# Convolution module, two gated feed-forward blocks and ALiBi attention with RMS norms

A Trainium2 kernel in Tile, and a series of changes to it. Each change is traced through the code, then its result is given.

The kernel keeps 256 positions of a 2048-wide residual stream in `hT` and passes it through a gated depthwise-convolution module, a gated feed-forward block, causal attention with distance biases and a second feed-forward block. Weight blocks arrive in the order of the list `blocks`; `emit_block` loads each one and splits all but the native blocks into `hi` and `lo`, so that three reduced-precision products stand for one fp32 product, while `next_block` by default keeps two blocks ahead of use. In the convolution each of 16 units of `cT` sums 31 taps, divided among the tensor engine (through `diag`, in the last units), vector accumulation in PSUM, and scalar products added on GpSimd. Work that should trail a projection is queued with `later(n, fn)` and runs on the (n + 1)-th following `tick()`, so ticks fix the order in which the code issues it. Tile derives the semaphores from that order and gives each tag its fixed number of slots.

## The inputs

The reference program's inputs, by name, type and shape:

~~~text
x: float32 [1, 256, 2048]
a_norm_g: float32 [1, 2048]
conv_w1: float32 [1, 2048, 4096]
conv_b1: float32 [1, 4096]
conv_dw: float32 [1, 31, 2048]
conv_dw_b: float32 [1, 2048]
conv_ln_g: float32 [1, 2048]
conv_ln_b: float32 [1, 2048]
conv_w2: float32 [1, 2048, 2048]
conv_b2: float32 [1, 2048]
kv_norm_g: float32 [2048]
w_k: float32 [2048, 2048]
w_v: float32 [2048, 2048]
b_norm_g: float32 [1, 2048]
w_q: float32 [1, 2048, 2048]
w_o: float32 [1, 2048, 2048]
ffn_norm_g: float32 [2, 2048]
ffn_w_gate: float32 [2, 2048, 5632]
ffn_w_up: float32 [2, 2048, 5632]
ffn_w_down: float32 [2, 5632, 2048]
final_norm_g: float32 [2048]
~~~

## The kernel

This version passes the check below.

~~~python
from contextlib import ExitStack, nullcontext
import numpy as np
import concourse.bass as bass
import concourse.tile as tile
from concourse import mybir
from concourse._compat import with_exitstack
F32 = mybir.dt.float32
F32R = mybir.dt.float32r
AF = mybir.ActivationFunctionType
ALU = mybir.AluOpType
AX = mybir.AxisListType
PSUM = bass.MemoryType.PSUM
P = 128
D = 2048
S = 256
DT = D // P
F = 5632
FT = F // P
NH = 16
TAPS = 31
PAD = TAPS - 1
RMS_EPS = 1e-6
LN_EPS = 1e-5
SCALE = P ** -0.5
SLOPES = [2.0 ** (-8.0 * (h + 1) / NH) for h in range(NH)]
BRANCHES = ((128, 1), (512, 4), (2048, 16))
GK, NB = 4, 256
GKV, NBV = 2, 512
RAW, AHEAD = 4, 2
NATIVE = 4
TAPS_OF = [(6, 0)] * 14 + [(6, 6), (3, 16)]
_VEC = {}
_NV = 0
for _n, _w in (("a_g", DT), ("b1", 2 * DT), ("dw", DT * TAPS), ("dw_b", DT), ("ln_g", DT), ("ln_b", DT),
               ("b2", DT), ("kv_g", DT), ("b_g", DT), ("f0_g", DT), ("f1_g", DT), ("eps", 2)):
    _VEC[_n] = _NV
    _NV += _w
C_ONES, C_ID, C_DIST, C_CNT = 0, P, 2 * P, 5 * P
_NC = 8 * P
def _constants():
    c = np.zeros((P, _NC), np.float32)
    c[:, C_ONES:C_ONES + P] = 1.0 / D
    c[:, C_ID:C_ID + P] = np.eye(P, dtype=np.float32)
    p = np.arange(P)[:, None]
    k = np.arange(P)[None, :]
    for i, (qo, ko) in enumerate(((0, 0), (P, 0), (P, P))):
        dist = (p + qo) - (k + ko)
        cnt = np.zeros((P, P), np.float32)
        for window, dil in BRANCHES:
            cnt += (dist >= 0) & (dist % dil == 0) & (dist <= window)
        c[:, C_DIST + i * P:C_DIST + (i + 1) * P] = np.where(cnt > 0, dist, 1e30)
        c[:, C_CNT + i * P:C_CNT + (i + 1) * P] = cnt
    return c
FIRST, LINE = 16512, 512
def _up(n, k):
    return -(-n // k) * k
def _bc(ap, n):
    return ap.unsqueeze(1).broadcast_to([ap.shape[0], n, ap.shape[1]])
@with_exitstack
def trunk(ctx: ExitStack, tc: tile.TileContext, xT, vec, const, w1, w2, wk, wv, wq, wo, wg0, wu0, wd0, wg1, wu1, wd1, fing, out):
    nc = tc.nc
    fp = ctx.enter_context(tc.tile_pool(name="fp", bufs=1))
    vecs = fp.tile([P, _NV], F32, name="vecs")
    small = {n: [fp.tile([P, 8], F32, name=f"{n}{i}") for i in range(k)] for n, k in (("table", 2), ("rstdn", 1), ("den", 3), ("m", 2), ("ss", 2))}
    turn = dict.fromkeys(small, 0)
    used_b = _up(4 * _NV, 32) + 32 * sum(map(len, small.values()))
    fp.tile([P, (_up(FIRST + used_b, LINE) - FIRST - used_b) // 4], F32, name="fill")
    def little(name, n):
        i = turn[name]
        turn[name] = (i + 1) % len(small[name])
        return small[name][i][:, 0:n]
    cp = ctx.enter_context(tc.tile_pool(name="cp", bufs=1))
    rp = ctx.enter_context(tc.tile_pool(name="rp", bufs=1))
    wp = ctx.enter_context(tc.tile_pool(name="wp", bufs=1))
    sp = ctx.enter_context(tc.tile_pool(name="sp", bufs=2))
    cst = cp.tile([P, _NC], F32, name="cst")
    nc.scalar.dma_start(vecs[:, 0:3 * DT], vec[:, 0:3 * DT])
    ones = cst[:, C_ONES:C_ONES + P]
    ident = cst[:, C_ID:C_ID + P]
    rms_eps, ln_eps = (vecs[:, _VEC["eps"] + i:_VEC["eps"] + i + 1] for i in range(2))
    distm = cst[:, C_DIST:C_DIST + 3 * P]
    cnt = cst[:, C_CNT:C_CNT + 3 * P]
    def v(name, i, n=1):
        o = _VEC[name] + i
        return vecs[:, o:o + n]
    hT = rp.tile([P, DT, S], F32, name="hT")
    def new_x(pool, name, n=DT):
        return pool.tile([P, n, 2, S], F32R, name=name)
    blocks = []
    def plan(w, u, kt_n, gk=GK):
        blocks.extend((w, u, g, gk) for g in range(kt_n // gk))
    TURNS = ((0, 0), (1, 0), (0, 1), (1, 1), (0, 2), (0, 3), (1, 2), (1, 3))
    blocks.extend((w1, u, g, GK) for u, g in TURNS)
    for u in range(2, DT):
        plan(w1, u, DT)
    for g in range(DT // GK):
        blocks.extend((w2, u, g, GK) for u in range(2))
    for u in range(2, DT // 2):
        plan(w2, u, DT)
    for wg, wu, wd in ((wg0, wu0, wd0), (wg1, wu1, wd1)):
        for u in range(FT // 2):
            plan(wg, u, DT)
            plan(wu, u, DT)
        if wd is wd1:
            for c in range(D // NBV):
                plan(wd, c, FT, GKV)
        else:
            for u in range(DT // 2):
                plan(wd, u, FT)
            for c in range(D // NBV):
                plan(wv, c, DT, GKV)
            for w in (wk, wq, wo):
                for u in range(DT // 2):
                    plan(w, u, DT)
    ready = []
    used = [0]
    conv_pool = []
    def emit_block():
        i = len(ready)
        w, u, g, gk = blocks[i]
        shape = [P, gk, GK * NB // gk]
        native = NATIVE if g == 0 and (w is w1 or w is w2 and u < 2) else 0
        if native:
            raw = conv_pool[0].tile(shape, F32, name="rawn", bufs=2)
        else:
            raw = wp.tile(shape, F32, name="raw", bufs=RAW)
        hi = lo = None
        if native < gk:
            hi = wp.tile(shape, F32R, name="whi", bufs=AHEAD + 1)
            lo = wp.tile(shape, F32R, name="wlo", bufs=AHEAD + 1)
        src = w[u, g].rearrange("p (k n) -> p k n", k=gk)
        with_x = w is w1 and u == 0
        step = gk if not with_x else 1 if g == 0 else 2
        for s in range(0, gk, step):
            if with_x:
                load_x(GK * g + s, step)
            part = slice(s, s + step)
            nc.sync.dma_start(raw[:, part, :], src[:, part, :])
            part = slice(max(s, native), s + step)
            if part.start < part.stop:
                nc.scalar.copy(hi[:, part, :], raw[:, part, :])
                eng = nc.gpsimd if (w is w1 and u > 1) or (w is w2 and u < 2 and (u, g) in ((0, 1), (1, 1), (0, 2))) else nc.vector
                eng.tensor_tensor(out=lo[:, part, :], in0=raw[:, part, :], in1=hi[:, part, :].bitcast(F32), op=ALU.subtract)
        ready.append((raw, hi, lo))
        if with_x and g == DT // GK - 1:
            x_loaded()
    def next_block(w, u, g, ahead=AHEAD):
        i = used[0]
        used[0] += 1
        assert blocks[i][:3] == (w, u, g)
        while len(ready) < min(len(blocks), i + 1 + ahead):
            emit_block()
        return ready[i]
    queue = []
    def later(n, fn):
        queue.append([n, fn])
    def tick():
        for e in queue:
            e[0] -= 1
        for e in [e for e in queue if e[0] < 0]:
            queue.remove(e)
            e[1]()
    def flush():
        while queue:
            tick()
    one = ctx.enter_context(tc.tile_pool(name="one", bufs=1, space=PSUM))
    psum = []
    narrow_first = [False]
    def block(bk, x, hi, lo, tiles, kt_n):
        def wide():
            for kt, j, m, ws in tiles:
                nc.tensor.matmul(bk[:, m, :, :], hi[:, j, ws], x[:, kt, :, :], start=kt == 0, stop=kt == kt_n - 1 and m_last,
                                 skip_group_check=True)
        def narrow():
            for kt, j, m, ws in tiles:
                nc.tensor.matmul(bk[:, m, 0, :], lo[:, j, ws], x[:, kt, 0, :], start=False, stop=kt == kt_n - 1 and not m_last,
                                 skip_group_check=True)
        m_last = narrow_first[0] and tiles[0][0] > 0
        for fn in (narrow, wide) if m_last else (wide, narrow):
            fn()
        narrow_first[0] = not m_last
    def bank2():
        return psum[-1].tile([P, 2, 2, S], F32, name="pp", bufs=2)
    def aux(shape):
        return psum[-1].tile(shape, F32, name="aux", bufs=3 if len(psum) > 1 else 5)
    def project(w, u, kt_n, x):
        bk = bank2()
        for g in range(kt_n // GK):
            hi, lo = next_block(w, u, g)[1:]
            block(bk, x, hi, lo, [(g * GK + j, j, m, slice(m * P, (m + 1) * P)) for j in range(GK) for m in range(2)], kt_n)
            tick()
        return bk
    def project_mixed(w, units, x, xf):
        bks = [aux([P, 2, S]) if i else psum[-1].tile([P, 2, S], F32, name="pp", bufs=2) for i in range(len(units))]
        for u, g in TURNS if len(units) > 1 else [(0, g) for g in range(DT // GK)]:
            raw, hi, lo = next_block(w, units[u], g)
            for j in range(GK):
                kt = g * GK + j
                for m in range(2):
                    if kt < NATIVE:
                        passes = ((raw, xf[:, j, :]),)
                    else:
                        passes = ((hi, x[:, kt, 0, :]), (hi, x[:, kt, 1, :]), (lo, x[:, kt, 0, :]))
                    for i, (a, b) in enumerate(passes):
                        nc.tensor.matmul(bks[u][:, m, :], a[:, j, m * P:(m + 1) * P], b, start=kt == 0 and m == 0 and i == 0,
                                         stop=kt == DT - 1 and i == len(passes) - 1, skip_group_check=True)
            tick()
            if g == DT // GK - 1:
                yield bks[u]
    def project_pair(w, xf, x, bks):
        parts = [next_block(w, u, 0, 0)[0] for u in range(2)]
        for s in range(0, GK, 2):
            for bk, raw in zip(bks, parts):
                for kt in (s, s + 1):
                    for m in range(2):
                        nc.tensor.matmul(bk[:, m, 0, :], raw[:, kt, m * P:(m + 1) * P], xf[:, kt, :], start=kt == 0, stop=False,
                                         skip_group_check=True)
            yield
        for g in range(1, DT // GK):
            for u, bk in enumerate(bks):
                hi, lo = next_block(w, u, g, 0)[1:]
                tiles = [(g * GK + j, j, m, slice(m * P, (m + 1) * P)) for j in range(GK) for m in range(2)]
                for wide in ((True, False), (False, True))[u]:
                    for kt, j, m, ws in tiles:
                        if not wide:
                            nc.tensor.matmul(bk[:, m, 0, :], lo[:, j, ws], x[:, kt, 0, :], start=False, stop=False, skip_group_check=True)
                        else:
                            nc.tensor.matmul(bk[:, m, :, :], hi[:, j, ws], x[:, kt, :, :], start=False, stop=kt == DT - 1,
                                             skip_group_check=True)
                yield
    def project_nat(w, c, x, kt_n=DT, done=None):
        n = kt_n // GKV
        held = AHEAD + 1 if done else 0
        if done:
            outs = [aux([P, NBV]) for _ in range(2)]
        else:
            bk = bank2()
            outs = [bk[:, t, :, :].rearrange("p a b -> p (a b)") for t in range(2)]
        def tiles(hi, lo, g, j, t):
            kt = g * GKV + j
            o = outs[t]
            ts = slice(t * P, (t + 1) * P)
            nc.tensor.matmul(o, x[:, kt, 0, ts], hi[:, j, :], start=kt == 0, stop=False)
            nc.tensor.matmul(o, x[:, kt, 0, ts], lo[:, j, :], start=False, stop=False)
            nc.tensor.matmul(o, x[:, kt, 1, ts], hi[:, j, :], start=False, stop=kt == kt_n - 1)
        for g in range(n - held):
            hi, lo = next_block(w, c, g)[1:]
            for j in range(GKV):
                for t in range(2):
                    tiles(hi, lo, g, j, t)
            tick()
        last = []
        for t in range(2) if done else ():
            for g in range(n - held, n):
                if t == 0:
                    last.append(next_block(w, c, g)[1:])
                for j in range(GKV):
                    tiles(*last[g - n + held], g, j, t)
            done(t, outs[t])
        return outs
    def collect(bk, pool, name, bufs):
        t = pool.tile([P, 2, S], F32, name=name, bufs=bufs)
        nc.scalar.copy(t, bk[:, :, 1, :])
        nc.vector.tensor_tensor(out=t, in0=bk[:, :, 0, :], in1=t, op=ALU.add)
        return t
    def split_scaled(x, i, g):
        nc.scalar.activation(x[:, i, 0, :], hT[:, i, :], AF.Identity, scale=g)
        nc.vector.scalar_tensor_tensor(out=x[:, i, 1, :], in0=hT[:, i, :], scalar=g, in1=x[:, i, 0, :].bitcast(F32),
                                       op0=ALU.mult, op1=ALU.subtract)
    def table(func, ins):
        with tc.issue_after(ins):
            nc.scalar.activation(little("table", 1), ones[:, 0:1], func)
    class Norm:
        def __init__(self):
            self.acc = sp.tile([P, 2, S], F32, name="sqacc", bufs=2)
            self.n = 0
        def add(self, pair, square=nc.scalar, add=nc.gpsimd):
            sq = sp.tile([P, 2, S], F32, name="sq") if self.n else self.acc
            if square is nc.scalar:
                nc.scalar.activation(sq, pair, AF.Square)
            else:
                square.tensor_tensor(out=sq, in0=pair, in1=pair, op=ALU.mult)
            if self.n:
                add.tensor_tensor(out=self.acc, in0=self.acc, in1=sq, op=ALU.add)
            self.n += 1
        def rstd(self):
            st = aux([P, S])
            for i in range(2):
                nc.tensor.matmul(st, ones, self.acc[:, i, :], start=i == 0, stop=i == 1)
            r = sp.tile([P, S], F32, name="rstd")
            nc.scalar.activation(r, st, AF.Sqrt, bias=rms_eps)
            nc.vector.reciprocal(r, r)
            self.r = r
        def rstd_nat(self):
            st = aux([P, 2])
            for t in range(2):
                for i in range(2):
                    nc.tensor.matmul(st[:, t:t + 1], self.acc[:, i, t * P:(t + 1) * P], ones[:, 0:1], start=i == 0, stop=i == 1)
            r = little("rstdn", 2)
            nc.scalar.activation(r, st, AF.Sqrt, bias=rms_eps)
            nc.vector.reciprocal(r, r)
            self.rn = r
    def residual(bk, u, bias, norm):
        h2 = hT[:, 2 * u:2 * u + 2, :]
        if bias is None:
            nc.vector.tensor_tensor(out=h2, in0=bk[:, :, 0, :], in1=h2, op=ALU.add)
        else:
            for i in range(2):
                nc.vector.scalar_tensor_tensor(out=h2[:, i, :], in0=bk[:, i, 0, :], scalar=v(bias, 2 * u + i), in1=h2[:, i, :],
                                               op0=ALU.add, op1=ALU.add)
        nc.vector.tensor_tensor(out=h2, in0=bk[:, :, 1, :], in1=h2, op=ALU.add)
        norm.add(h2)
    def out_proj(w, kt_n, x, bias, g, first=()):
        nx = new_x(rp, "x")
        norm = Norm()
        for u in range(DT // 2):
            residual(first[u] if u < len(first) else project(w, u, kt_n, x), u, bias, norm)
            for i in (2 * u, 2 * u + 1):
                split_scaled(nx, i, v(g, i))
        return nx, norm
    x = new_x(rp, "x")
    norm = Norm()
    with tc.tile_pool(name="cv", bufs=1) as cv, tc.tile_pool(name="cvu", bufs=1) as cvu:
        conv_psum = ExitStack()
        psum.append(conv_psum.enter_context(tc.tile_pool(name="psc", bufs=1, space=PSUM)))
        conv_pool.append(cv)
        cT = cv.tile([P, DT, S], F32, name="cT")
        xf = cv.tile([P, NATIVE, S], F32, name="xf")
        diag = cv.tile([P, sum(n for _, n in TAPS_OF), P], F32, name="diag", tag="z")
        up = cvu.tile([P, DT, PAD + S], F32, name="up")
        nc.gpsimd.memset(up[:, :, 0:PAD], 0.0)
        warm = little("table", 1)
        nc.scalar.activation(warm, up[:, 0, 0:1], AF.Identity)
        def load_x(kt, n):
            nc.sync.dma_start(hT[:, kt:kt + n, :], xT[:, kt:kt + n, :])
            for j in range(kt, kt + n):
                if j < NATIVE:
                    nc.vector.tensor_scalar(out=xf[:, j, :], in0=hT[:, j, :], scalar1=v("a_g", j), scalar2=None, op0=ALU.mult)
                else:
                    split_scaled(x, j, v("a_g", j))
        def x_loaded():
            nc.sync.dma_start(cst, const)
            nc.sync.dma_start(vecs[:, 3 * DT:], vec[:, 3 * DT:])
            for j in range(0, DT, 2):
                norm.add(hT[:, j:j + 2, :], *((nc.gpsimd, nc.gpsimd) if j < 4 else (nc.scalar, nc.vector)))
        shift = None
        def glu(bk, j):
            nc.vector.tensor_tensor(out=bk, in0=bk, in1=_bc(norm.r, 2), op=ALU.mult)
            gate = cv.tile([P, S], F32, name="gate", bufs=2)
            sigmoid = nc.scalar.activation(gate, bk[:, 0, :], AF.Sigmoid, bias=v("b1", DT + j))
            nc.vector.scalar_tensor_tensor(out=up[:, j, PAD:], in0=bk[:, 1, :], scalar=v("b1", j), in1=gate, op0=ALU.add, op1=ALU.mult)
            return sigmoid.ins
        on_diag = [(j, k) for j in range(DT) for k in range(TAPS_OF[j][1])]
        n_diag = len(on_diag)
        def set_diag(i):
            j, k = on_diag[i]
            nc.scalar.activation(diag[:, i, :], ident, AF.Copy, scale=v("dw", j * TAPS + k))
        def conv(j):
            n_pool, n_pe = TAPS_OF[j]
            n_vec = TAPS - n_pool - n_pe
            acc = [aux([P, S]) for _ in range(3 if j == DT - 1 else 2)]
            pe_acc = acc[-1]
            begun = n_pe > 0 and j < DT - 1
            parts = []
            leaves = 0
            def tap(k):
                return up[:, j, k:k + S], v("dw", j * TAPS + k)
            def on_pe():
                for k in range(n_pe):
                    nc.tensor.matmul(pe_acc, diag[:, on_diag.index((j, k)), :], tap(k)[0], start=k == 0, stop=k == n_pe - 1)
            def on_vector(k, i):
                win, w = tap(k)
                if i < 2 and not (i and begun):
                    nc.scalar.activation(acc[i], win, AF.Copy, scale=w)
                else:
                    nc.vector.scalar_tensor_tensor(out=acc[i % 2], in0=win, scalar=w, in1=acc[i % 2], op0=ALU.mult, op1=ALU.add)
            def products(lo, hi):
                for k in range(lo, hi):
                    if k % 4 == 0:
                        parts.append(cv.tile([P, 4, S], F32, name="prod", bufs=3))
                    dst = parts[-1][:, k % 4, :]
                    if k == n_pool:
                        nc.scalar.activation(dst, shift, AF.Copy, scale=-1.0)
                    else:
                        win, w = tap(TAPS - n_pool + k)
                        if k == 0:
                            i = nc.scalar.activation(dst, win, AF.Identity, scale=w, bias=v("dw_b", j))
                        else:
                            i = nc.scalar.activation(dst, win, AF.Copy, scale=w)
                        last_product[:] = [i.ins]
            def step(n):
                if n == 0:
                    nonlocal leaves
                    leaves = n_pool + (shift is not None)
                if n == 0 and n_pe:
                    on_pe()
                vector = [i for i in range(n_vec) if i * 4 // n_vec == n]
                if j == DT - 1:
                    for i in vector:
                        on_vector(n_pe + i, i)
                if n < 2:
                    products(*((0, 4) if n == 0 else (4, leaves)))
                if j < DT - 1:
                    for i in vector:
                        on_vector(n_pe + i, i)
                a = parts[0]
                if n == 2:
                    for q in range(4, leaves, 4):
                        m = min(4, leaves - q)
                        nc.gpsimd.tensor_tensor(out=a[:, 0:m, :], in0=a[:, 0:m, :], in1=parts[q // 4][:, 0:m, :], op=ALU.add)
                    for m in (2, 1):
                        nc.gpsimd.tensor_tensor(out=a[:, 0:m, :], in0=a[:, 0:m, :], in1=a[:, m:2 * m, :], op=ALU.add)
                if n == 3:
                    for i, b in enumerate(acc):
                        nc.vector.tensor_tensor(out=cT[:, j, :], in0=b, in1=cT[:, j, :] if i else a[:, 0, :], op=ALU.add)
            return step
        def set_shift():
            nonlocal shift
            st = aux([P, S])
            nc.tensor.matmul(st, ones, cT[:, 0, :], start=True, stop=True)
            shift = cv.tile([P, S], F32, name="shift")
            nc.scalar.activation(shift, st, AF.Copy, scale=float(DT))
        last_product = []
        st = one.tile([P, 2, S], F32, name="st", tag="one")
        left = []
        sqa = []
        def stats(j):
            if j in (0, DT - 3, DT - 2, DT - 1):
                sq = cv.tile([P, S], F32, name=f"sq{j}", bufs=1)
                nc.scalar.activation(sq, cT[:, j, :], AF.Square)
                if j == 0:
                    sqa.append(sq)
            else:
                sq = cv.tile([P, S], F32, name="sq", bufs=2)
                nc.scalar.activation(sq, cT[:, j, :], AF.Square)
                nc.gpsimd.tensor_tensor(out=sqa[0], in0=sqa[0], in1=sq, op=ALU.add)
            nc.tensor.matmul(st[:, 0, :], ones, cT[:, j, :], start=j == 0, stop=j == DT - 1, skip_group_check=True)
            if j == DT - 3:
                nc.tensor.matmul(st[:, 1, :], ones, sqa[0], start=False, stop=False, skip_group_check=True)
            if j >= DT - 3:
                nc.tensor.matmul(st[:, 1, :], ones, sq, start=False, stop=j == DT - 1, skip_group_check=True)
        for j in range(DT):
            if j != 1:
                product = project_mixed(w1, (j, j + 1) if j == 0 else (j,), x, xf)
            bk = next(product)
            if j == 0:
                norm.rstd()
                later(6, set_shift)
                later(8, lambda: nc.gpsimd.tensor_tensor(out=cT[:, 0:2, :], in0=cT[:, 0:2, :], in1=_bc(shift, 2), op=ALU.subtract))
            with tc.high_priority() if j != 1 else nullcontext():
                sigmoid = glu(bk, j)
            step = conv(j)
            for n in range(4):
                later(n, lambda step=step, n=n: step(n))
            if 4 <= j < 13:
                with tc.issue_after(sigmoid):
                    for k in range((j - 4) * n_diag // 9, (j - 3) * n_diag // 9):
                        set_diag(k)
            if j < DT - 3:
                later(12, lambda j=j: stats(j))
            else:
                left.append(j)
        flush()
        table(AF.Sqrt, last_product[-1])
        for _ in range(3):
            emit_block()
        for j in left:
            stats(j)
        conv_psum.close()
        psum.append(ctx.enter_context(tc.tile_pool(name="ps", bufs=1, space=PSUM)))
        z = cv.tile([P, DT, 2, S], F32R, name="z", tag="z")
        bks = [bank2(), bank2()]
        pair = project_pair(w2, cT, z, bks)
        with tc.manual_schedule(engines={mybir.EngineType.Activation, mybir.EngineType.DVE, mybir.EngineType.Pool}):
            mu = cv.tile([P, S], F32, name="mu")
            rl = sp.tile([P, S], F32, name="rstd")
            groups = [(0, 1), (1, 1)] + [(j, 2) for j in range(2, DT, 2)]
            def centred(j, n, eng, m):
                c2 = cT[:, j:j + n, :]
                eng.tensor_tensor(out=c2, in0=c2, in1=_bc(m, n), op=ALU.subtract)
            def scaled(j, n):
                c2 = cT[:, j:j + n, :]
                nc.vector.tensor_tensor(out=c2, in0=c2, in1=_bc(st[:, 1, :], n), op=ALU.mult)
                for q in range(j, j + n):
                    nc.scalar.activation(cT[:, q, :], cT[:, q, :], AF.Silu, bias=v("ln_b", q), scale=v("ln_g", q))
            def parted(j, n):
                nc.vector.tensor_copy(z[:, j:j + n, 0, :], cT[:, j:j + n, :])
                nc.vector.tensor_tensor(out=z[:, j:j + n, 1, :], in0=cT[:, j:j + n, :], in1=z[:, j:j + n, 0, :].bitcast(F32), op=ALU.subtract)
            nc.scalar.activation(rl, st[:, 0, :], AF.Square)
            nc.scalar.copy(mu, st[:, 0, :])
            centred(*groups[0], nc.vector, st[:, 0, :])
            nc.vector.tensor_tensor(out=rl, in0=st[:, 1, :], in1=rl, op=ALU.subtract)
            nc.scalar.activation(rl, rl, AF.Sqrt, bias=ln_eps)
            centred(*groups[1], nc.vector, st[:, 0, :])
            for j, n in groups[5:]:
                centred(j, n, nc.gpsimd, mu)
            nc.vector.reciprocal(st[:, 1, :], rl)
            for i, (j, n) in enumerate(groups):
                if 2 <= i < 5:
                    centred(j, n, nc.vector, st[:, 0, :])
                scaled(j, n)
                if j in (1, 2):
                    next(pair)
                if j >= 8:
                    parted(j - 4, 2)
                if j == 10:
                    next(pair)
                    next(pair)
            emit_block()
            parted(12, 2)
            next(pair)
            parted(14, 2)
            next(pair)
            emit_block()
            emit_block()
            next(pair)
            next(pair)
            parted(0, 2)
            parted(2, 2)
        x, norm = out_proj(w2, DT, z, "b2", "f0_g", bks)
    silu = []
    def ffn_hidden(ff, wg, wu, x, norm):
        hid = new_x(ff, "hid", FT)
        for u in range(FT // 2):
            if u == 0:
                later(1, norm.rstd)
            bg = project(wg, u, DT, x)
            t = collect(bg, ff, "t", 4)
            nc.gpsimd.tensor_tensor(out=t, in0=t, in1=_bc(norm.r, 2), op=ALU.mult)
            silu.append(nc.scalar.activation(t, t, AF.Silu).ins)
            nc.gpsimd.tensor_tensor(out=t, in0=t, in1=_bc(norm.r, 2), op=ALU.mult)
            o = collect(project(wu, u, DT, x), ff, "t", 4)
            nc.vector.tensor_tensor(out=o, in0=o, in1=t, op=ALU.mult)
            nc.scalar.copy(hid[:, 2 * u:2 * u + 2, 0, :], o)
            nc.gpsimd.tensor_tensor(out=hid[:, 2 * u:2 * u + 2, 1, :], in0=o, in1=hid[:, 2 * u:2 * u + 2, 0, :].bitcast(F32),
                                    op=ALU.subtract)
        return hid
    with tc.tile_pool(name="ff", bufs=1) as ff:
        x, norm = out_proj(wd0, FT, ffn_hidden(ff, wg0, wu0, x, norm), None, "kv_g")
    with tc.tile_pool(name="at", bufs=1) as ap:
        vn = ap.tile([P, 2, D], F32, name="vn")
        kT = ap.tile([P, DT, S], F32, name="kT")
        o = new_x(ap, "o")
        def head(h, q):
            e = ap.tile([P, 3 * P], F32, name="e", bufs=3)
            den = little("den", 2)
            pT = ap.tile([P, 3, P], F32, name="pT", bufs=2)
            halves = ((0, slice(0, P)), (1, slice(P, 3 * P)))
            def weights():
                sc = aux([P, 3 * P])
                nc.tensor.matmul(sc[:, 0:P], q[:, 0:P], kT[:, h, 0:P], start=True, stop=True)
                nc.tensor.matmul(sc[:, P:3 * P], q[:, P:S], kT[:, h, :], start=True, stop=True)
                nc.vector.scalar_tensor_tensor(out=e, in0=distm, scalar=-SLOPES[h] / SCALE, in1=sc, op0=ALU.mult, op1=ALU.add)
                m = little("m", 2)
                for t, sl in halves:
                    nc.vector.tensor_reduce(out=m[:, t:t + 1], in_=e[:, sl], axis=AX.X, op=ALU.max)
                nc.vector.tensor_scalar(out=m, in0=m, scalar1=-SCALE, scalar2=None, op0=ALU.mult)
                for t, sl in halves:
                    nc.scalar.activation(e[:, sl], e[:, sl], AF.Exp, bias=m[:, t:t + 1], scale=SCALE)
                for t, sl in halves:
                    nc.vector.scalar_tensor_tensor(out=e[:, sl], in0=e[:, sl], scalar=1.0, in1=cnt[:, sl], op0=ALU.mult,
                                                   op1=ALU.mult, accum_out=den[:, t:t + 1])
                nc.vector.reciprocal(den, den)
                for t, sl in halves:
                    nc.scalar.activation(e[:, sl], e[:, sl], AF.Identity, scale=den[:, t:t + 1])
            def transpose():
                pt = one.tile([P, 3, P], F32, name="pt", tag="one")
                for a in range(3):
                    nc.tensor.transpose(pt[:, a, :], e[:, a * P:(a + 1) * P], ident)
                nc.scalar.copy(pT, pt)
            def values():
                po = aux([P, S])
                nc.tensor.matmul(po, vn[:, 0, h * P:(h + 1) * P], pT[:, 0:2, :], start=True, stop=False)
                nc.tensor.matmul(po[:, P:S], vn[:, 1, h * P:(h + 1) * P], pT[:, 2, :], start=False, stop=True)
                nc.scalar.copy(o[:, h, 0, :], po)
                nc.vector.tensor_tensor(out=o[:, h, 1, :], in0=po, in1=o[:, h, 0, :].bitcast(F32), op=ALU.subtract)
            for n, fn in zip((1, 3, 4) if h < NH - 2 else (0, 1, 2), (weights, transpose, values)):
                later(n, fn)
        later(1, norm.rstd)
        later(1, norm.rstd_nat)
        for c in range(D // NBV):
            bk = project_nat(wv, c, x)
            for t in range(2):
                nc.scalar.activation(vn[:, t, c * NBV:(c + 1) * NBV], bk[t], AF.Identity,
                                     scale=norm.rn[:, t:t + 1])
        for u in range(DT // 2):
            if u == DT // 2 - 1:
                for j in range(DT):
                    later(j // GK, lambda j=j: split_scaled(x, j, v("b_g", j)))
            t = collect(project(wk, u, DT, x), ap, "t", 3)
            nc.gpsimd.tensor_tensor(out=kT[:, 2 * u:2 * u + 2, :], in0=t, in1=_bc(norm.r, 2), op=ALU.mult)
        for u in range(DT // 2):
            qT = collect(project(wq, u, DT, x), ap, "t", 3)
            nc.vector.tensor_tensor(out=qT, in0=qT, in1=_bc(norm.r, 2), op=ALU.mult)
            for i in range(2):
                head(2 * u + i, qT[:, i, :])
        x, norm = out_proj(wo, DT, o, None, "f1_g")
    with tc.tile_pool(name="ff", bufs=1) as ff:
        hid = ffn_hidden(ff, wg1, wu1, x, norm)
        table(AF.Sqrt, silu[-1])
        both = new_x(rp, "x").bitcast(F32).rearrange("p t a s -> p (t a s)").rearrange("p (i t n) -> p i t n", i=2, t=2)
        hn, on = both[:, 0, :, :], both[:, 1, :, :]
        ss = [little("ss", 8) for t in range(2)]
        gain = []
        for c in range(D // NBV):
            gain.append(ff.tile([P, 2, S], F32, name="t", bufs=4).rearrange("p a b -> p (a b)"))
            nc.scalar.dma_start(gain[c], fing[:, c * NBV:(c + 1) * NBV])
        def turn_over(i, t):
            pt = aux([P, 4, P])
            for a in range(4):
                nc.tensor.transpose(pt[:, a, :], hT[:, 4 * i + a, t * P:(t + 1) * P], ident)
            nc.scalar.copy(hn[:, t, 4 * i * P:4 * (i + 1) * P], pt.rearrange("p a b -> p (a b)"))
        for i in range(DT // 4):
            for t in range(2):
                later(2 * i + t, lambda i=i, t=t: turn_over(i, t))
        def add(c, t, p):
            cs = slice(c * NBV, (c + 1) * NBV)
            nc.vector.tensor_tensor(out=hn[:, t, cs], in0=p, in1=hn[:, t, cs], op=ALU.add)
            nc.vector.scalar_tensor_tensor(out=on[:, t, cs], in0=hn[:, t, cs], scalar=1.0, in1=hn[:, t, cs], op0=ALU.mult, op1=ALU.mult,
                                           accum_out=ss[t][:, c:c + 1])
            if c < D // NBV - 1:
                nc.gpsimd.tensor_tensor(out=on[:, t, cs], in0=hn[:, t, cs], in1=gain[c], op=ALU.mult)
        for c in range(D // NBV - 1):
            bk = project_nat(wd1, c, hid, FT)
            for t in range(2):
                add(c, t, bk[t])
        for t in range(2):
            r = ss[t][:, 4:5]
            nc.vector.tensor_reduce(out=r, in_=ss[t][:, 0:3], axis=AX.X, op=ALU.add)
            nc.vector.tensor_scalar(out=r, in0=r, scalar1=1.0 / D, scalar2=RMS_EPS, op0=ALU.mult, op1=ALU.add)
        def done(t, p):
            c = D // NBV - 1
            add(c, t, p)
            r = ss[t][:, 5:6]
            nc.scalar.activation(r, ss[t][:, c:c + 1], AF.Sqrt, scale=1.0 / D, bias=ss[t][:, 4:5])
            nc.vector.reciprocal(r, r)
            for i, eng in ((0, nc.scalar), (2, nc.vector), (1, nc.scalar), (3, nc.vector)):
                cs = slice(i * NBV, (i + 1) * NBV)
                if i == c:
                    nc.vector.scalar_tensor_tensor(out=on[:, t, cs], in0=hn[:, t, cs], scalar=r, in1=gain[c], op0=ALU.mult, op1=ALU.mult)
                elif eng is nc.scalar:
                    nc.scalar.activation(on[:, t, cs], on[:, t, cs], AF.Identity, scale=r)
                else:
                    nc.vector.tensor_scalar(out=on[:, t, cs], in0=on[:, t, cs], scalar1=r, scalar2=None, op0=ALU.mult)
                (nc.scalar if eng is nc.scalar else nc.sync).dma_start(out[t, :, cs], on[:, t, cs])
        project_nat(wd1, D // NBV - 1, hid, FT, done)
def _rows(a):
    return np.ascontiguousarray(a.reshape(-1, P).T)
def _blocks(w, gk=GK, nb=NB):
    k, n = w.shape
    b = w.reshape(k // (gk * P), gk, P, n // nb, nb).transpose(3, 0, 2, 1, 4)
    return np.ascontiguousarray(b).reshape(n // nb, k // (gk * P), P, gk * nb)
def _layout(x, a_norm_g, conv_w1, conv_b1, conv_dw, conv_dw_b, conv_ln_g, conv_ln_b, conv_w2, conv_b2, kv_norm_g,
            w_k, w_v, b_norm_g, w_q, w_o, ffn_norm_g, ffn_w_gate, ffn_w_up, ffn_w_down, final_norm_g):
    dw = conv_dw[0].reshape(TAPS, DT, P).transpose(2, 1, 0).reshape(P, DT * TAPS)
    parts = [_rows(a_norm_g[0]), _rows(conv_b1[0]), dw, _rows(conv_dw_b[0]), _rows(conv_ln_g[0]), _rows(conv_ln_b[0]),
             _rows(conv_b2[0]), _rows(kv_norm_g), _rows(b_norm_g[0]), _rows(ffn_norm_g[0]), _rows(ffn_norm_g[1]),
             np.broadcast_to(np.float32([RMS_EPS, LN_EPS]), (P, 2))]
    w1 = conv_w1[0].reshape(D, 2, DT, P)[:, ::-1].transpose(0, 2, 1, 3).reshape(D, 2 * D)
    return {
        "xT": np.ascontiguousarray(x[0].T.reshape(DT, P, S).transpose(1, 0, 2)),
        "vec": np.ascontiguousarray(np.concatenate(parts, axis=1)),
        "const": _constants(),
        "w1": _blocks(w1), "w2": _blocks(conv_w2[0]), "wk": _blocks(w_k), "wv": _blocks(w_v, GKV, NBV), "wq": _blocks(w_q[0]),
        "wo": _blocks(w_o[0]),
        "wg0": _blocks(ffn_w_gate[0]), "wu0": _blocks(ffn_w_up[0]), "wd0": _blocks(ffn_w_down[0]),
        "wg1": _blocks(ffn_w_gate[1]), "wu1": _blocks(ffn_w_up[1]), "wd1": _blocks(ffn_w_down[1], GKV, NBV),
        "fing": np.ascontiguousarray(np.broadcast_to(final_norm_g, (P, D))),
    }
def kernel(**inputs):
    import concourse.bacc as bacc
    from concourse.bass_utils import run_bass_kernel_spmd
    arrays = _layout(**{n: np.asarray(a) for n, a in inputs.items()})
    nc = bacc.Bacc("TRN2", target_bir_lowering=False, num_devices=1)
    args = [nc.dram_tensor(n, a.shape, mybir.dt.from_np(a.dtype), kind="ExternalInput").ap() for n, a in arrays.items()]
    o = nc.dram_tensor("out", (2, P, D), F32, kind="ExternalOutput").ap()
    with tile.TileContext(nc) as tc:
        trunk(tc, *args, o)
    r = run_bass_kernel_spmd(nc, [arrays], core_ids=[0])
    got = r.results[0]["out"]
    return np.ascontiguousarray(got).reshape(1, S, D)
~~~

## The check

Each version is built for the chip and then run in the instruction-level simulator with its race detector on. The run must end, and the outputs must be finite and agree with the reference within bounds. A version can fail by a data race (a PSUM bank conflict among them), a semaphore race, a deadlock, NaN or inf, wrong values, a read of memory that it has not written, or a refusal by the build. The simulator fills memory that was never written with NaN and refuses most reads of bytes that still belong to an earlier tile. Tile gives a tile its slot at its first write; tiles of one tag take their slots in the order in which the code first writes them, while other ready work may be reordered; a deadlock over slots is found when the kernel is built.

## Change 1, to the kernel above

~~~diff
--- before.py
+++ after.py
@@ -28,7 +28,7 @@
 GKV, NBV = 2, 512
 RAW, AHEAD = 4, 2
 NATIVE = 4
-TAPS_OF = [(6, 0)] * 14 + [(6, 6), (3, 16)]
+TAPS_OF = [(6, 0)] * 13 + [(6, 6), (6, 10), (3, 16)]
 _VEC = {}
 _NV = 0
 for _n, _w in (("a_g", DT), ("b1", 2 * DT), ("dw", DT * TAPS), ("dw_b", DT), ("ln_g", DT), ("ln_b", DT),
@@ -446,8 +446,8 @@
             if j == 0:
                 norm.rstd()
                 later(6, set_shift)
-                later(8, lambda: nc.gpsimd.tensor_tensor(out=cT[:, 0:2, :], in0=cT[:, 0:2, :], in1=_bc(shift, 2), op=ALU.subtract))
-            with tc.high_priority() if j != 1 else nullcontext():
+                later(8, lambda: nc.gpsimd.tensor_tensor(out=cT[:, 0:3, :], in0=cT[:, 0:3, :], in1=_bc(shift, 3), op=ALU.subtract))
+            with tc.high_priority():
                 sigmoid = glu(bk, j)
             step = conv(j)
             for n in range(4):
~~~

The change gives units 13 and 14 six and ten taps on the tensor engine, widens the deferred subtraction of `shift` from two units of `cT` to three, and runs every `glu` at high priority. Two things are to be checked: whether `diag` holds every entry that `on_pe` reads for unit 13, and whether `cT[:, 2, :]` is written, without `shift` already in it, before the deferred subtraction.

`TAPS_OF` gives units 13, 14 and 15 tensor-engine taps of 6, 10 and 16, so `on_diag` has 32 entries. The calls of `set_diag` for j from 4 to 12 run through index 31, since 9 * 32 // 9 is 32. Unit 13 owns indices 0 to 5, set at j = 4 and 5, and its `on_pe` is issued in iteration 14. `diag` is complete there.

Ticks are counted from the first `yield`. Iteration 1 resumes the generator for ticks 1 and 2, and iteration 2 gives ticks 3 to 6. Only then are the four steps of unit 2 queued, for ticks 7 to 10. The subtraction, `later(8, ...)` from iteration 0, runs on tick 9, while `step(3)`, the first writer of `cT[:, 2, :]`, runs on tick 10. The GpSimd instruction with `in0=cT[:, 0:3, :]` therefore reads a third unit that nothing has written.

Unit 2 also has `-shift` among its own seven leaves, because `set_shift` precedes its `step(0)` on tick 7. On a chip `step(3)` would overwrite the garbage harmlessly; the simulator refuses the read.

Verdict: it reads memory that it has not written, or goes out of bounds.

Result: the version read memory that it had not written, or went out of bounds.

~~~text
RuntimeError: Attempt to read data for sbuf tensor cT_99 (id: 21) accessed memory that's partially uninitialized
~~~

## Change 2, to the kernel above

~~~diff
--- before.py
+++ after.py
@@ -28,7 +28,7 @@
 GKV, NBV = 2, 512
 RAW, AHEAD = 4, 2
 NATIVE = 4
-TAPS_OF = [(6, 0)] * 14 + [(6, 6), (3, 16)]
+TAPS_OF = [(6, 0)] * 13 + [(6, 6), (6, 10), (3, 16)]
 _VEC = {}
 _NV = 0
 for _n, _w in (("a_g", DT), ("b1", 2 * DT), ("dw", DT * TAPS), ("dw_b", DT), ("ln_g", DT), ("ln_b", DT),
@@ -205,8 +205,7 @@
                         nc.tensor.matmul(bks[u][:, m, :], a[:, j, m * P:(m + 1) * P], b, start=kt == 0 and m == 0 and i == 0,
                                          stop=kt == DT - 1 and i == len(passes) - 1, skip_group_check=True)
             tick()
-            if g == DT // GK - 1:
-                yield bks[u]
+        return bks
     def project_pair(w, xf, x, bks):
         parts = [next_block(w, u, 0, 0)[0] for u in range(2)]
         for s in range(0, GK, 2):
@@ -440,14 +439,14 @@
             if j >= DT - 3:
                 nc.tensor.matmul(st[:, 1, :], ones, sq, start=False, stop=j == DT - 1, skip_group_check=True)
         for j in range(DT):
-            if j != 1:
-                product = project_mixed(w1, (j, j + 1) if j == 0 else (j,), x, xf)
-            bk = next(product)
+            if j == 0:
+                first = project_mixed(w1, (0, 1), x, xf)
+            bk = first[j] if j < 2 else project_mixed(w1, (j,), x, xf)[0]
             if j == 0:
                 norm.rstd()
                 later(6, set_shift)
-                later(8, lambda: nc.gpsimd.tensor_tensor(out=cT[:, 0:2, :], in0=cT[:, 0:2, :], in1=_bc(shift, 2), op=ALU.subtract))
-            with tc.high_priority() if j != 1 else nullcontext():
+                later(8, lambda: nc.gpsimd.tensor_tensor(out=cT[:, 0:3, :], in0=cT[:, 0:3, :], in1=_bc(shift, 3), op=ALU.subtract))
+            with tc.high_priority():
                 sigmoid = glu(bk, j)
             step = conv(j)
             for n in range(4):
~~~

The change makes `project_mixed` return both banks after all eight turns, redistributes the tensor-engine taps, and subtracts `shift` from three units of `cT` at once. Two things are to be checked: whether `cT[:, 2, :]` is complete and free of `shift` when the deferred subtraction reads it, and whether the three slots of `prod` suffice with the steps of units 0 and 1 on the same ticks.

The first `project_mixed` spends its eight ticks before anything is queued, and iteration 1 takes `first[1]` without a tick. Counted from there, iteration 2 gives ticks 1 to 4, which run the four steps of units 0 and 1 together. Unit 2's steps fall on ticks 5 to 8, `set_shift` on tick 7 and the subtraction on tick 9. Unit 2's `step(0)` on tick 5 finds `shift` still None, so `leaves` is 6 and holds no `-shift`; its `step(3)` finishes `cT[:, 2, :]` on tick 8. Unit 3 starts on tick 9 with seven leaves. Every unit loses `shift` once.

Each of units 0 and 1 writes one `prod` tile on tick 1 and one on tick 2, in the order A0, A1, B0, B1. Three slots hold the first three. B1 waits for a release by unit 0: GpSimd's last read of B0 in `step(2)`, or vector's read of A0 in `step(3)`. Those instructions need only A0, B0 and unit 0's accumulators, whose scalar writes are issued on tick 1. None needs B1, so no circle forms.

Verdict: it passes the check.

Result: the version passed the check.

## Change 3, on top of change 2

~~~diff
--- before.py
+++ after.py
@@ -28,7 +28,7 @@
 GKV, NBV = 2, 512
 RAW, AHEAD = 4, 2
 NATIVE = 4
-TAPS_OF = [(6, 0)] * 13 + [(6, 6), (6, 10), (3, 16)]
+TAPS_OF = [(6, 0)] * 14 + [(6, 10), (3, 16)]
 _VEC = {}
 _NV = 0
 for _n, _w in (("a_g", DT), ("b1", 2 * DT), ("dw", DT * TAPS), ("dw_b", DT), ("ln_g", DT), ("ln_b", DT),
@@ -89,8 +89,8 @@
     blocks = []
     def plan(w, u, kt_n, gk=GK):
         blocks.extend((w, u, g, gk) for g in range(kt_n // gk))
-    TURNS = ((0, 0), (1, 0), (0, 1), (1, 1), (0, 2), (0, 3), (1, 2), (1, 3))
-    blocks.extend((w1, u, g, GK) for u, g in TURNS)
+    for g in range(DT // GK):
+        blocks.extend((w1, u, g, GK) for u in range(2))
     for u in range(2, DT):
         plan(w1, u, DT)
     for g in range(DT // GK):
@@ -192,19 +192,20 @@
         return bk
     def project_mixed(w, units, x, xf):
         bks = [aux([P, 2, S]) if i else psum[-1].tile([P, 2, S], F32, name="pp", bufs=2) for i in range(len(units))]
-        for u, g in TURNS if len(units) > 1 else [(0, g) for g in range(DT // GK)]:
-            raw, hi, lo = next_block(w, units[u], g)
-            for j in range(GK):
-                kt = g * GK + j
-                for m in range(2):
-                    if kt < NATIVE:
-                        passes = ((raw, xf[:, j, :]),)
-                    else:
-                        passes = ((hi, x[:, kt, 0, :]), (hi, x[:, kt, 1, :]), (lo, x[:, kt, 0, :]))
-                    for i, (a, b) in enumerate(passes):
-                        nc.tensor.matmul(bks[u][:, m, :], a[:, j, m * P:(m + 1) * P], b, start=kt == 0 and m == 0 and i == 0,
-                                         stop=kt == DT - 1 and i == len(passes) - 1, skip_group_check=True)
-            tick()
+        for g in range(DT // GK):
+            for u, bk in zip(units, bks):
+                raw, hi, lo = next_block(w, u, g)
+                for j in range(GK):
+                    kt = g * GK + j
+                    for m in range(2):
+                        if kt < NATIVE:
+                            passes = ((raw, xf[:, j, :]),)
+                        else:
+                            passes = ((hi, x[:, kt, 0, :]), (hi, x[:, kt, 1, :]), (lo, x[:, kt, 0, :]))
+                        for i, (a, b) in enumerate(passes):
+                            nc.tensor.matmul(bk[:, m, :], a[:, j, m * P:(m + 1) * P], b, start=kt == 0 and m == 0 and i == 0,
+                                             stop=kt == DT - 1 and i == len(passes) - 1, skip_group_check=True)
+                tick()
         return bks
     def project_pair(w, xf, x, bks):
         parts = [next_block(w, u, 0, 0)[0] for u in range(2)]
~~~

The change replaces `TURNS` by strict alternation of the first two units of `w1` in both the plan and `project_mixed`, and leaves ten tensor-engine taps on unit 14 and none on unit 13. Two things are to be checked: whether `blocks` lists the blocks in the order in which `next_block` asks for them, and whether each `x[:, kt]` is loaded before the first matmul that reads it.

The plan appends `(w1, 0, g)` and `(w1, 1, g)` for g from 0 to 3, so block (u, g) has index 2g + u. `project_mixed` loops over g outside and `zip(units, bks)` inside, asking for (0, 0), (1, 0), (0, 1) and so on to (1, 3). The assertion in `next_block` compares equal at all eight calls. A single later unit asks for g = 0 to 3, exactly what `plan(w1, u, DT)` lists.

`emit_block` calls `load_x` whenever `w is w1 and u == 0`: four single loads at g = 0, two double loads at each later g. Block (0, g) has index 2g, and `next_block` emits through index i + 2 before it returns, so the loads of units 4g to 4g + 3 are issued before the matmuls of call 2g, the first that read them. Block (0, 3), index 6, is already emitted at call 4. For `kt < NATIVE` the matmuls read `raw` and `xf`, which `emit_block` and its `load_x` have filled by then.

Alternation does not mix sums: unit 0 accumulates in a `pp` bank and unit 1 in an `aux` bank, each with one `start`.

Verdict: it passes the check.

Result: the version passed the check.

## Change 4, to the kernel above

~~~diff
--- before.py
+++ after.py
@@ -26,7 +26,7 @@
 BRANCHES = ((128, 1), (512, 4), (2048, 16))
 GK, NB = 4, 256
 GKV, NBV = 2, 512
-RAW, AHEAD = 4, 2
+RAW, AHEAD = 3, 2
 NATIVE = 4
 TAPS_OF = [(6, 0)] * 14 + [(6, 6), (3, 16)]
 _VEC = {}
@@ -126,8 +126,8 @@
             raw = wp.tile(shape, F32, name="raw", bufs=RAW)
         hi = lo = None
         if native < gk:
-            hi = wp.tile(shape, F32R, name="whi", bufs=AHEAD + 1)
-            lo = wp.tile(shape, F32R, name="wlo", bufs=AHEAD + 1)
+            hi = wp.tile(shape, F32R, name="whi", bufs=AHEAD + 2)
+            lo = wp.tile(shape, F32R, name="wlo", bufs=AHEAD + 2)
         src = w[u, g].rearrange("p (k n) -> p k n", k=gk)
         with_x = w is w1 and u == 0
         step = gk if not with_x else 1 if g == 0 else 2
@@ -166,29 +166,32 @@
     one = ctx.enter_context(tc.tile_pool(name="one", bufs=1, space=PSUM))
     psum = []
     narrow_first = [False]
-    def block(bk, x, hi, lo, tiles, kt_n):
+    def group(bk, x, parts, kt, kt_n):
+        tiles = [(kt + i * GK + j, hi[:, j, m * P:(m + 1) * P], lo[:, j, m * P:(m + 1) * P], m) for i, (hi, lo) in enumerate(parts)
+                 for j in range(GK) for m in range(2)]
+        turned = narrow_first[0] and kt > 0
         def wide():
-            for kt, j, m, ws in tiles:
-                nc.tensor.matmul(bk[:, m, :, :], hi[:, j, ws], x[:, kt, :, :], start=kt == 0, stop=kt == kt_n - 1 and m_last,
-                                 skip_group_check=True)
+            for k, hi, _, m in tiles:
+                nc.tensor.matmul(bk[:, m, :, :], hi, x[:, k, :, :], start=k == 0, stop=k == kt_n - 1 and turned, skip_group_check=True)
         def narrow():
-            for kt, j, m, ws in tiles:
-                nc.tensor.matmul(bk[:, m, 0, :], lo[:, j, ws], x[:, kt, 0, :], start=False, stop=kt == kt_n - 1 and not m_last,
-                                 skip_group_check=True)
-        m_last = narrow_first[0] and tiles[0][0] > 0
-        for fn in (narrow, wide) if m_last else (wide, narrow):
+            for k, _, lo, m in tiles:
+                nc.tensor.matmul(bk[:, m, 0, :], lo, x[:, k, 0, :], start=False, stop=k == kt_n - 1 and not turned, skip_group_check=True)
+        for fn in (narrow, wide) if turned else (wide, narrow):
             fn()
-        narrow_first[0] = not m_last
+        narrow_first[0] = not turned
     def bank2():
         return psum[-1].tile([P, 2, 2, S], F32, name="pp", bufs=2)
     def aux(shape):
         return psum[-1].tile(shape, F32, name="aux", bufs=3 if len(psum) > 1 else 5)
     def project(w, u, kt_n, x):
         bk = bank2()
-        for g in range(kt_n // GK):
-            hi, lo = next_block(w, u, g)[1:]
-            block(bk, x, hi, lo, [(g * GK + j, j, m, slice(m * P, (m + 1) * P)) for j in range(GK) for m in range(2)], kt_n)
-            tick()
+        n = kt_n // GK
+        step = 1 if w is wo and u == 0 else 2
+        for g in range(0, n, step):
+            parts = [next_block(w, u, q)[1:] for q in range(g, min(g + step, n))]
+            group(bk, x, parts, g * GK, kt_n)
+            for _ in parts:
+                tick()
         return bk
     def project_mixed(w, units, x, xf):
         bks = [aux([P, 2, S]) if i else psum[-1].tile([P, 2, S], F32, name="pp", bufs=2) for i in range(len(units))]
@@ -425,7 +428,7 @@
         left = []
         sqa = []
         def stats(j):
-            if j in (0, DT - 3, DT - 2, DT - 1):
+            if j in (0, DT - 2, DT - 1):
                 sq = cv.tile([P, S], F32, name=f"sq{j}", bufs=1)
                 nc.scalar.activation(sq, cT[:, j, :], AF.Square)
                 if j == 0:
@@ -433,7 +436,8 @@
             else:
                 sq = cv.tile([P, S], F32, name="sq", bufs=2)
                 nc.scalar.activation(sq, cT[:, j, :], AF.Square)
-                nc.gpsimd.tensor_tensor(out=sqa[0], in0=sqa[0], in1=sq, op=ALU.add)
+                if j < DT - 3:
+                    nc.gpsimd.tensor_tensor(out=sqa[0], in0=sqa[0], in1=sq, op=ALU.add)
             nc.tensor.matmul(st[:, 0, :], ones, cT[:, j, :], start=j == 0, stop=j == DT - 1, skip_group_check=True)
             if j == DT - 3:
                 nc.tensor.matmul(st[:, 1, :], ones, sqa[0], start=False, stop=False, skip_group_check=True)
@@ -472,7 +476,7 @@
         bks = [bank2(), bank2()]
         pair = project_pair(w2, cT, z, bks)
         with tc.manual_schedule(engines={mybir.EngineType.Activation, mybir.EngineType.DVE, mybir.EngineType.Pool}):
-            mu = cv.tile([P, S], F32, name="mu")
+            mu = cv.tile([P, S], F32, name="mu", tag="shift")
             rl = sp.tile([P, S], F32, name="rstd")
             groups = [(0, 1), (1, 1)] + [(j, 2) for j in range(2, DT, 2)]
             def centred(j, n, eng, m):
~~~

The change makes `project` work on two blocks at a time through `group`, trades one `raw` slot for one more each of `whi` and `wlo`, and drops two small `cv` buffers. Two things are to be checked: whether the pools open during the convolution fit in a partition together, and whether `AHEAD + 2` slots hold both blocks that `group` reads and those prefetched behind them.

A weight block is 4 KiB per partition, so `wp` holds 3 + 4 + 4 blocks, 44 KiB. In `cv` stand `cT` 16, `xf` 4, tag `z` 32, `rawn` 8, `prod` 12, `gate` 2, `sq` 2, three single squares 3, and `shift` with `mu` 1: 80 KiB. With `fp` 3.375, `cp` 4, `rp` 48, `sp` 10 and `up` 17.875, the sum is 207.25 KiB. The Trainium skill's page "SBUF — State Buffer" leaves 224 − 16 = 208, and `FIRST` takes only 128 bytes more. `mu` is written after `flush()` has issued the last read of `shift`.

`group` reads blocks i and i + 1 after two calls of `next_block`, which emit through i + 3. Blocks i to i + 3 fill the four `whi` and four `wlo` slots; block i + 3 displaces i − 1, whose matmuls are already issued. A tile of tag `raw` is read only by the copy and subtraction in its own `emit_block`, so three suffice.

For `wo` at u = 0 the step stays 1, so heads 14 and 15 write `o` on tick 3, before g = 3 reads it.

Verdict: it passes the check.

Result: the version passed the check.

## Change 5, on top of change 2

~~~diff
--- before.py
+++ after.py
@@ -394,12 +394,12 @@
                 if n == 0 and n_pe:
                     on_pe()
                 vector = [i for i in range(n_vec) if i * 4 // n_vec == n]
-                if j == DT - 1:
+                if n_pe:
                     for i in vector:
                         on_vector(n_pe + i, i)
                 if n < 2:
                     products(*((0, 4) if n == 0 else (4, leaves)))
-                if j < DT - 1:
+                if not n_pe:
                     for i in vector:
                         on_vector(n_pe + i, i)
                 a = parts[0]
~~~

The change issues the `on_vector` taps before `products` for every unit with tensor-engine taps, where only the last unit had that order. Two things are to be checked: whether `acc[1]` holds the sum from `on_pe` before `on_vector` adds into it for units 13 and 14, and whether the two conditions together run each vector tap exactly once for every unit.

For units 13 and 14 `conv` takes two `aux` tiles, `pe_acc = acc[-1]` is `acc[1]`, and `begun` is true. In `step(0)` the line `if n == 0 and n_pe:` stands above both vector loops, so six or ten matmuls, the first with `start=k == 0`, write `acc[1]` ahead of any vector tap. Then i = 0 writes `acc[0]` by a scalar activation, and i = 1 fails `not (i and begun)` and adds into `acc[1]`. That addition reads the tile the matmuls wrote, and Tile puts a wait on it. Unit 15 has three tiles: `on_pe` fills `acc[2]`, and scalar activations start `acc[0]` and `acc[1]`.

The list `vector` divides i = 0 to n_vec − 1 over the four steps without overlap, with n_vec of 19, 15 and 12 for units 13, 14 and 15 and 25 for the rest. `if n_pe:` and `if not n_pe:` are complementary, so one loop runs per step and each tap once. `products` writes only `prod` tiles, and `leaves` is set above both loops, so the swapped order alters none of its operands.

Verdict: it passes the check.

Result: the version passed the check.

## Change 6, on top of change 4

~~~diff
--- before.py
+++ after.py
@@ -428,7 +428,7 @@
         left = []
         sqa = []
         def stats(j):
-            if j in (0, DT - 2, DT - 1):
+            if j in (0, DT - 3, DT - 2, DT - 1):
                 sq = cv.tile([P, S], F32, name=f"sq{j}", bufs=1)
                 nc.scalar.activation(sq, cT[:, j, :], AF.Square)
                 if j == 0:
@@ -436,8 +436,7 @@
             else:
                 sq = cv.tile([P, S], F32, name="sq", bufs=2)
                 nc.scalar.activation(sq, cT[:, j, :], AF.Square)
-                if j < DT - 3:
-                    nc.gpsimd.tensor_tensor(out=sqa[0], in0=sqa[0], in1=sq, op=ALU.add)
+                nc.gpsimd.tensor_tensor(out=sqa[0], in0=sqa[0], in1=sq, op=ALU.add)
             nc.tensor.matmul(st[:, 0, :], ones, cT[:, j, :], start=j == 0, stop=j == DT - 1, skip_group_check=True)
             if j == DT - 3:
                 nc.tensor.matmul(st[:, 1, :], ones, sqa[0], start=False, stop=False, skip_group_check=True)
~~~

The change gives the square of unit `DT - 3` its own buffer in `cv` again and removes the condition on the addition into `sqa[0]`. Two things are to be checked: whether the square of every unit enters `st[:, 1, :]` exactly once, and whether `cv` with the added buffer fits in a partition beside `wp`, `cvu` and the other open pools.

With `DT - 3` in the tuple, units 0, 13, 14 and 15 have squares of their own, and the `else` branch is reached only by units 1 to 12. Each of those twelve is added into `sqa[0]`, which is the square of unit 0. At j = 13 one matmul enters `sqa[0]` into `st[:, 1, :]`, and the condition `j >= DT - 3` enters the squares of 13, 14 and 15 singly. All sixteen enter once.

Sizes per partition in KiB: `fp` 3.375, `cp` 4, `rp` 48 (`hT` 16, `x` 32), `wp` 44 (eleven blocks of 4), `sp` 10. In `cv` stand `cT` 16, `xf` 4, tag `z` 32, `rawn` 8, `prod` 12, `gate` 2, `shift` with `mu` 1, `sq` 2 and four named squares 4, which make 81. The sum is 190.375.

The Trainium skill's page "SBUF — State Buffer" gives 224 less 16 for descriptors, 208, so at most 17.625 KiB, or 18,048 bytes, remain. `up` in `cvu` needs 16 * 286 * 4 = 18,304 bytes. The pool cannot be placed.

Verdict: the build refuses it.

Result: the version was refused by the build.

~~~text
ValueError: Not enough space for pool "cvu" with 17.875 kb per partition, max_allocated=0 in MemoryType.SB. There was 17.46875 kb per partition left
  Pool allocated at kernel.py:326
  line 681, in kernel: trunk(tc, *args, o)
~~~

## Change 7, to the kernel above

~~~diff
--- before.py
+++ after.py
@@ -28,7 +28,7 @@
 GKV, NBV = 2, 512
 RAW, AHEAD = 4, 2
 NATIVE = 4
-TAPS_OF = [(6, 0)] * 14 + [(6, 6), (3, 16)]
+TAPS_OF = [(6, 0)] * 14 + [(6, 0), (3, 16)]
 _VEC = {}
 _NV = 0
 for _n, _w in (("a_g", DT), ("b1", 2 * DT), ("dw", DT * TAPS), ("dw_b", DT), ("ln_g", DT), ("ln_b", DT),
~~~

The change takes the six tensor-engine taps of unit 14 away and leaves them to `on_vector`, so that only the last unit uses `diag`. Two things are to be checked: whether `acc[1]` of unit 14 gets its first write from `on_vector` now that `begun` is false, and whether `set_diag` fills all sixteen entries of `diag` before `on_pe` reads them.

Unit 14 now has `n_pe` = 0 and `n_vec` = 31 − 6 = 25, and `begun = n_pe > 0 and j < DT - 1` is false. In `step(0)` its vector taps are i = 0 to 6. For i = 0 and i = 1 the test `i < 2 and not (i and begun)` holds, so scalar activations write `acc[0]` and `acc[1]`; i = 2 is the first to add. Taps 0 to 24 go through `on_vector` and 25 to 30 through `products`, so all 31 are present, and `step(3)` adds both tiles into `cT[:, 14, :]`.

`on_diag` lists only (15, 0) to (15, 15). With `n_diag` = 16 the bounds for j = 4 to 12 are 0, 1, 3, 5, 7, 8, 10, 12, 14, 16, so `set_diag` writes every entry once by iteration 12. Unit 15's `step(0)` is queued at the end of iteration 15 and issued by `flush()`. Its `on_pe` looks up the same indices, 0 to 15, and Tile orders those matmuls behind the scalar writes of `diag`.

Verdict: it passes the check.

Result: the version passed the check.
